# A change to a kernel

A Trainium2 kernel in raw Bass. Each change is traced through the code before it is run; then its result is given, and at the end why.

## The inputs

From the reference program:

~~~python
D_MODEL = 1024
BATCH = 1
SEQ = 512
DEPTH = 2
MLA_HEADS = 8
MLA_NOPE = 64
MLA_ROPE = 32
MLA_V = 64
Q_LORA = 256
KV_LORA = 256
DIFF_HEADS = 4
DIFF_D = 64
D_FF = 4 * D_MODEL
MLA_WIDTH = MLA_HEADS * MLA_V
DIFF_WIDTH = DIFF_HEADS * 2 * DIFF_D
D_MIX = MLA_WIDTH + DIFF_WIDTH
OFF_CQ = 0
OFF_CKV = OFF_CQ + Q_LORA
OFF_KR = OFF_CKV + KV_LORA
OFF_DQ = OFF_KR + MLA_ROPE
OFF_DK = OFF_DQ + DIFF_HEADS * 2 * DIFF_D
OFF_DV = OFF_DK + DIFF_HEADS * 2 * DIFF_D
P_IN = OFF_DV + DIFF_HEADS * 2 * DIFF_D
Q_BLOCK = 128
ROPE_THETA = 10000.0
EPS = 1e-6
SUBLN_EPS = 1e-5
kernel_name = "hybrid_mla_diffattn_alibi_encoder"
_drawn_inputs = setup_inputs
def setup_inputs(seed: int = 0) -> dict:
    key = jax.random.key(seed)
    ks = jax.random.split(key, 18)
    f32 = jnp.float32
    L = DEPTH
    def w(k, shape, fan_in):
        return jax.random.normal(k, shape, f32) * (fan_in ** -0.5)
    def gain(k, shape):
        return 1.0 + 0.01 * jax.random.normal(k, shape, f32)
    return {
        "x": jax.random.normal(ks[0], (BATCH, SEQ, D_MODEL), f32),
        "w_in": w(ks[1], (L, D_MODEL, P_IN), D_MODEL),
        "g_mix": gain(ks[2], (L, D_MODEL)),
        "g_q": gain(ks[3], (L, Q_LORA)),
        "g_kv": gain(ks[4], (L, KV_LORA)),
        "w_uq": w(ks[5], (L, Q_LORA, MLA_HEADS * (MLA_NOPE + MLA_ROPE)), Q_LORA),
        "w_ukv": w(ks[6], (L, KV_LORA, MLA_HEADS * (MLA_NOPE + MLA_V)), KV_LORA),
        "lam_q1": 0.1 * jax.random.normal(ks[7], (L, DIFF_D), f32),
        "lam_k1": 0.1 * jax.random.normal(ks[8], (L, DIFF_D), f32),
        "lam_q2": 0.1 * jax.random.normal(ks[9], (L, DIFF_D), f32),
        "lam_k2": 0.1 * jax.random.normal(ks[10], (L, DIFF_D), f32),
        "g_sub": gain(ks[11], (L, 2 * DIFF_D)),
        "w_out": w(ks[12], (L, D_MIX, D_MODEL), D_MIX),
        "g_mlp": gain(ks[13], (L, D_MODEL)),
        "w_up": w(ks[14], (L, D_MODEL, D_FF), D_MODEL),
        "w_down": w(ks[15], (L, D_FF, D_MODEL), D_FF),
        "g_final": gain(ks[16], (D_MODEL,)),
    }
def setup_inputs(seed=0):
    import zlib
    import numpy as np
    out = dict(_drawn_inputs(seed))
    spreads = {}
    factors = {'g_mix': 5.301,
     'g_q': 8.0,
     'g_kv': 8.0,
     'lam_q2': 4.606,
     'g_sub': 26.975,
     'g_mlp': 5.051,
     'g_final': 32.244}
    for name, (base, spread) in spreads.items():
        noise = np.random.default_rng([zlib.crc32(name.encode()), seed]).standard_normal(out[name].shape)
        drawn = base * np.exp(spread * noise) if base else spread * noise
        out[name] = __import__('jax').numpy.asarray(drawn.astype(out[name].dtype))
    for name, factor in factors.items():
        out[name] = (out[name] * factor).astype(out[name].dtype)
    return out
~~~

## The kernel

This version passes the check below. Parts that the changes do not touch are left out, as marked.

~~~python
import math
from contextlib import ExitStack
import concourse.bass as bass
from concourse import mybir
F32 = mybir.dt.float32
F32R = mybir.dt.float32r
ALU = mybir.AluOpType
ACT = mybir.ActivationFunctionType
AX_X = mybir.AxisListType.X
P = 128
SEQ, D_MODEL, DEPTH = 512, 1024, 2
KD = D_MODEL // P
TT = SEQ // P
MLA_HEADS, NOPE, ROPE, MLA_V = 8, 64, 32, 64
LORA = 256
KC = LORA // P
DIFF_HEADS, DIFF_D = 4, 64
D_FF = 4 * D_MODEL
QK = NOPE + ROPE
# ... lines 20 to 25 left out
EPS, SUBLN_EPS = 1e-6, 1e-5
ROPE_THETA = 10000.0
FC = 4
CHUNKS = D_FF // (FC * P)
BLK = 1024
NEGD = SEQ + (TT - 1) * P
C_TABQ, C_TABK, C_NEGD = 0, SEQ, 2 * SEQ
C_SIGN = C_NEGD + NEGD
C_INIT = C_SIGN + DEPTH
C_GSC = C_INIT + DEPTH
C_W = C_GSC + DEPTH
G_MIX, G_MLP = 0, DEPTH * KD
G_FINAL = 2 * DEPTH * KD
G_Q = G_FINAL + KD
G_KV = G_Q + DEPTH * KC
G_SUB = G_KV + DEPTH * KC
G_ROWS = G_SUB + DEPTH
# ... lines 43 to 45 left out
STEPS = DSTEPS + MSTEPS
LATENT_USES = ["cq0", "cq1", "ckv0", "ckv1", "kr"]
HEAD_USES = [f"{d}{g}" for g in range(DIFF_HEADS) for d in ("dk", "dq")]
FIRST_USES = HEAD_USES[:4]
# ... lines 50 to 53 left out
        for use in (f"dk{g}", f"dq{g}"):
# ... lines 55 to 57 left out
    for n, use in enumerate(("q0", "kp0", "v0", "v1", "v2", "q1", "v3")):
# ... lines 59 to 74 left out
FILL_USES = [u for n in range(STEPS) for u in ended(n)]
LAST_Q = f"q{MLA_HEADS - 1}"
HALVES = list(range(KD // 2, KD)) + list(range(KD // 2))
OUTM_USES = [f"outm{j}" for j in HALVES]
# ... lines 79 to 85 left out
MLP_USES = [f"{kind}{c}_{i}" for kind, c in mlp_order() for i in range(FC if kind == "up" else KD)]
EARLY_USES = LATENT_USES + FIRST_USES + FILL_USES
# ... lines 88 to 94 stand in the diff
BANK_USES = [0] * 4
for u in USES:
    NTH[u] = BANK_USES[BANK[u]]
    BANK_USES[BANK[u]] += 1
MISC = ["mix_c", "mix_b", "q_c", "q_b", "kv_c", "kv_b"]
# ... lines 100 to 102 left out
MISC_AT = {m: k for k, m in enumerate(MISC)}
BLOCKS = [(u, 0) for u in LATENT_USES] + [("dv", b) for b in range(TT)] + [(u, 0) for u in HEAD_USES]
# ... lines 105 to 108 left out
BLOCK_AT = {b: k for k, b in enumerate(BLOCKS)}
NBLK = len(BLOCKS)
STAGES = 2
RING = 4
SLOTS = RING + 1
OUTD_AT, OUTM_AT = BLOCK_AT[("outd", 0)], BLOCK_AT[("outm", 2)]
SLOT = [b % RING if b < OUTD_AT else
# ... lines 116 to 122 left out
    before = [a for a in range(b) if slots[a] == slots[b]]
# ... lines 124 to 127 left out
def trunk(nc, x, w_in, g_mix, g_q, g_kv, w_uq, w_ukv, lam_q1, lam_k1, lam_q2, lam_k2,
          g_sub, w_out, g_mlp, w_up, w_down, g_final, cst, out):
    at_byte = [16512]
    def place(name, shape, dt, at=None):
        size = 4 * int(math.prod(shape[1:]))
        if at is None:
            at = at_byte[0]
            at_byte[0] += -(-size // 32) * 32
        return nc.alloc_sbuf_tensor_at(name, shape, dt, offset=at)
# ... lines 137 to 139 left out
    region = at_byte[0]
# ... lines 141 to 147 left out
    kb = 1024
    v_pack = place("v_pack", [P, TT, MLA_HEADS, 2, MLA_V], F32R, region - 24 * kb)
    q_pack = place("q_pack", [P, 2, 2, SEQ], F32R, region + 16 * kb)
    k_pack = place("k_pack", [P, 4, 2, SEQ], F32R, region + 24 * kb)
# ... lines 152 to 157 stand in the diff
    stage = place("stage", [P, STAGES, BLK], F32)
    w_at = at_byte[0]
    w_hi = place("w_hi", [P, SLOTS, BLK], F32R)
# ... lines 161 to 163 left out
    scratch = at_byte[0] - 16 * kb
# ... lines 165 to 170 left out
    tmp_y = place("tmp_y", [P, 2, SEQ], F32)
    rb = place("rb", [P, SEQ], F32)
    krf = place("krf", [P, SEQ], F32)
    consts = place("consts", [P, C_W], F32)
    ident = place("ident", [P, P], F32)
    ones = place("ones", [P, P], F32)
# ... lines 177 to 179 left out
    rs = place("rs", [P, TT], F32)
    rs_mix = place("rs_mix", [P, TT], F32)
    g_rows = place("g_rows", [P, P], F32, region + 16 * kb)
    g_cols = place("g_cols", [P, G_ROWS], F32)
    gsl = place("gsl", [P, DEPTH], F32)
    lam_r = place("lam_r", [4, 2, DIFF_D], F32, region + 17 * kb)
    lam_s = place("lam_s", [4, 4], F32)
    lam_b = place("lam_b", [P, DEPTH], F32)
# ... lines 188 to 190 left out
    tabq = consts[:, C_TABQ:C_TABQ + SEQ]
    tabk = consts[:, C_TABK:C_TABK + SEQ]
    sign = consts[0:4, C_SIGN:C_SIGN + DEPTH]
# ... lines 194 to 199 stand in the diff
            per_layer[id(sem)] = per
            counters.append(sem)
            return sem
        def once(name):
            return ctx.enter_context(nc.semaphore(name))
        stage_full = [once(f"stage_full{s}") for s in range(STAGES)]
        w_hi_made, w_lo_made = counter("w_hi_made", NBLK), counter("w_lo_made", NBLK)
        proj_done = counter("proj_done", len(USES))
        bank_free = [counter(f"bank{b}_free", BANK_USES[b]) for b in range(4)]
        misc_done, misc_free = counter("misc_done", len(MISC)), counter("misc_free", len(MISC))
        u_hi_made, u_lo_made = counter("u_hi_made", 2 * KD), counter("u_lo_made", 2 * KD)
        sq_ready, ss_acc = counter("sq_ready", 2 * KD + 2 * KC), counter("ss_acc", 2 * KD + 2 * KC)
        pow_done, diag_ready = counter("pow_done", 4 + DIFF_HEADS), counter("diag_ready", 4 + DIFF_HEADS)
# ... lines 213 to 223 left out
        tr_done, pt_hi_made, pt_lo_made = (counter(n, STEPS) for n in ("tr_done", "pt_hi_made", "pt_lo_made"))
        o_half = counter("o_half", MLA_HEADS)
        o_hi_made, o_lo_made = counter("o_hi_made", KD), counter("o_lo_made", KD)
        hid_f, hid_hi_made, hid_lo_made = (counter(n, CHUNKS * FC) for n in ("hid_f", "hid_hi_made", "hid_lo_made"))
        chain_done = counter("chain_done", CHAIN)
# ... lines 229 to 235 stand in the diff
            return bank_free[BANK[use]]
        def read_out(l, use):
            return freed(use), val(freed(use), l, NTH[use] + 1)
        def taken(l, use):
            return freed(use), val(freed(use), l, NTH[use])
        def stream_ready(l, j):
            return read_out(l - 1, f"down{CHUNKS - 1}_{j}")
# ... lines 243 to 300 left out
        block = ctx.enter_context(nc.Block())
        @block.sync
# ... lines 303 to 313 stand in the diff
                    dst = stage[:, s, :]
                    if name == "dv":
# ... lines 316 to 333 left out
                    else:
# ... lines 335 to 337 left out
                            base = {"cq": OFF_CQ, "ckv": OFF_CKV, "dk": OFF_DK, "dq": OFF_DQ}[name[:-1]]
                            w, c0 = w_in, base + int(name[-1]) * P
# ... lines 340 to 348 stand in the diff
            nc.gpsimd.memset(ones[:, :], 1.0).then_inc(consts_made, 1)
            nc.gpsimd.memset(mhalf[:, :], -0.5).then_inc(consts_made, 1)
            pool.wait_ge(consts_made, 3)
            nc.gpsimd.affine_select(out=ident[:, :], in_=ident[:, :], compare_op=ALU.not_equal, fill=1.0,
                                    base=0, pattern=[[-1, P]], channel_multiplier=1).then_inc(consts_made, 1)
            def power(l, m, k, dst):
                pool.wait_ge(misc_free, val(misc_free, l, m + 1))
                nc.gpsimd.tensor_tensor(dst[:, :], rc[:, :], mhalf[:, :], ALU.pow).then_inc(pow_done, 1)
            for l in layers(pool):
                power(l, MISC_AT["mix_c"], 0, rs_mix)
                power(l, MISC_AT["q_c"], 1, rs)
                power(l, MISC_AT["kv_c"], 2, rs)
                for g in range(DIFF_HEADS):
                    power(l, MISC_AT[f"sub{g}_c"], 3 + g, rs)
                power(l, MISC_AT["mlp_c"], 3 + DIFF_HEADS, rs)
# ... lines 364 to 370 stand in the diff
            act.dma_start(g_rows[G_FINAL:G_FINAL + KD, :], g_final.rearrange("(t p) -> t p", p=P)).then_inc(g_in, 16)
            for side, (a, b) in enumerate(((lam_q1, lam_q2), (lam_k1, lam_k2))):
                act.dma_start(lam_r[0:2, side, :], a).then_inc(g_in, 16)
                act.dma_start(lam_r[2:4, side, :], b).then_inc(g_in, 16)
            act.wait_ge(lam_e, 1)
            nc.scalar.activation(lam_s[:, 1:2], lam_s[:, 0:1], ACT.Exp).then_inc(lam_e, 1)
            def split(l, b):
                s, r = SLOT[b], STAGE[b]
                act.wait_ge(*staged(l, b))
                act.wait_ge(*block_used(l, previous(b)))
                hi, st, parts = block_parts(b)
                for d, f, n in parts:
                    last = nc.scalar.activation(hi(w_hi, s)[:, :, d:d + n], st(r)[:, :, f:f + n], ACT.Copy)
                last.then_inc(w_hi_made, 1)
            def square(l, n, src):
                act.wait_ge(ss_acc, val(ss_acc, l, n - 1))
# ... lines 387 to 392 left out
            def t1(l, i):
                act.wait_ge(coef_ready, val(coef_ready, l, i + 1))
                t = 2 * (i % 3) + 1
                nc.scalar.activation(e_slot(t), e_slot(t), ACT.Copy, scale=coefs[:, t:t + 1]).then_inc(t1_ready, 1)
# ... lines 397 to 418 left out
            def gen(l, use):
# ... lines 420 to 425 left out
                elif use[0] == "v":
                    tt = int(use[1:])
# ... lines 428 to 430 left out
                elif use[0] == "k":
# ... lines 432 to 434 left out
                    if j == 1:
                        act.wait_ge(misc_done, val(misc_done, l, MISC_AT[f"pv{DIFF_HEADS - 1}"] + 1))
# ... lines 437 to 440 left out
                elif use[0] == "q":
# ... lines 442 to 444 left out
                    nc.scalar.activation(q_tile(hd)[0], tmp_y[0:QK, 0, :], ACT.Copy).then_inc(q_hi_made, 1)
            def pv_out(l, g):
                act.wait_ge(misc_done, val(misc_done, l, MISC_AT[f"pv{g}"] + 1))
                if g < DIFF_HEADS:
                    act.wait_ge(o_lo_made, val(o_lo_made, l, g))
                    nc.scalar.activation(tmp_s[:, 0, :], MISC_BANK[:, :], ACT.Copy)
                    nc.scalar.activation(tmp_s[:, 1, :], MISC_BANK[:, :], ACT.Square).then_inc(misc_free, 1)
                else:
                    act.wait_ge(misc_free, val(misc_free, l, MISC_AT[f"pv{g}"]))
                    nc.scalar.activation(tmp_s[0:MLA_V, 1, :], MISC_BANK[MLA_V:P, :], ACT.Copy).then_inc(o_half, 1)
            def o_split(l, n, t):
                if n < DIFF_HEADS:
                    act.wait_ge(misc_free, val(misc_free, l, MISC_AT[f"sub{n}_b"] + 1))
# ... lines 458 to 464 stand in the diff
                for j in range(KD):
                    act.wait_ge(*stream_ready(l, j))
                    if j == 0:
                        act.wait_ge(proj_done, val(proj_done, l - 1, USE[f"up{CHUNKS - 1}_{FC - 1}"] + 1))
# ... lines 469 to 474 stand in the diff
                        act.wait_ge(proj_done, val(proj_done, l, USE[use] + 1))
                        nc.scalar.activation(krf[0:2 * ROPE, :], bank[BANK[use]][2 * ROPE:4 * ROPE, :], ACT.Copy
                                             ).then_inc(kr_half, 1)
                    else:
                        act.wait_ge(*read_out(l, use))
# ... lines 480 to 487 stand in the diff
                    act.wait_ge(dv_done, val(dv_done, l, TT))
                    nc.scalar.activation(dv_hi[:, tt, :], DV_BANKS[tt][:, :], ACT.Copy, scale=rs_mix[:, tt:tt + 1]
                                         ).then_inc(dv_hi_made, 1)
                for use in FIRST_USES:
# ... lines 492 to 537 left out
                for j in HALVES[KD // 2:]:
                    act.wait_ge(proj_done, val(proj_done, l, USE[OUTM_USES[-1]] + 1))
# ... lines 540 to 543 left out
                for kind, c in mlp_order():
                    for i in range(FC):
# ... lines 546 to 550 left out
                        if kind == "up":
                            act.wait_ge(hid_f, val(hid_f, l, f + 1))
                            if i == 0:
                                if c >= 2:
                                    act.wait_ge(proj_done, val(proj_done, l, USE[f"down{c - 2}_{KD - 1}"] + 1))
                            nc.scalar.activation(hid_hi[:, c % 2, i, :], tmp_y[:, 1, :], ACT.Copy).then_inc(hid_hi_made, 1)
                            f += 1
# ... lines 558 to 563 stand in the diff
            def link(l, ins):
                chain[0] += 1
                ins.then_inc(chain_done, 1)
                dve.wait_ge(chain_done, val(chain_done, l, chain[0]))
            def split(l, b):
                s, r = SLOT[b], STAGE[b]
                dve.wait_ge(w_hi_made, val(w_hi_made, l, b + 1))
                if BLOCKS[b][0] == "kr":
                    dve.wait_ge(*block_used(l, previous(b)))
                hi, st, parts = block_parts(b)
                for d, f, n in parts:
                    dst = (hi(w_hi, s)[:, :, 2 * ROPE + d:2 * ROPE + d + n] if BLOCKS[b][0] == "kr"
                           else hi(w_lo, s)[:, :, d:d + n])
                    last = nc.vector.tensor_tensor(dst, st(r)[:, :, f:f + n],
                                                   hi(w_hi, s)[:, :, d:d + n].bitcast(F32), ALU.subtract)
                last.then_inc(w_lo_made, 1)
            def add_square(l, n, first):
                dve.wait_ge(sq_ready, val(sq_ready, l, n + 1))
                if first:
                    nc.vector.tensor_copy(ss[:, :], tmp_s[:, n % 2, :]).then_inc(ss_acc, 1)
                else:
                    dve.wait_ge(ss_acc, val(ss_acc, l, n))
                    nc.vector.tensor_tensor(ss[:, :], ss[:, :], tmp_s[:, n % 2, :], ALU.add).then_inc(ss_acc, 1)
            def stat_col(l, m, count, eps):
                dve.wait_ge(misc_done, val(misc_done, l, m + 1))
                nc.vector.tensor_scalar(rc[:, :], MISC_BANK[:, 0:TT], 1.0 / count, eps, ALU.mult, ALU.add
                                        ).then_inc(misc_free, 1)
            def stat_diag(l, k, src):
                dve.wait_ge(pow_done, val(pow_done, l, k + 1))
                for tt in range(TT):
                    last = nc.vector.tensor_scalar(diag[:, tt, :], ident[:, :], src[:, tt:tt + 1], None, ALU.mult)
                last.then_inc(diag_ready, 1)
            def stat_row(l, m, dst):
                dve.wait_ge(misc_done, val(misc_done, l, m + 1))
                nc.vector.tensor_copy(dst, MISC_BANK[:, :]).then_inc(misc_free, 1)
                dve.wait_ge(misc_free, val(misc_free, l, m + 1))
# ... lines 600 to 659 left out
            def gen_low(l, use):
# ... lines 661 to 667 left out
                elif use[0] == "v":
                    tt = int(use[1:])
# ... lines 670 to 680 left out
                elif use[0] == "q":
                    hd = int(use[1:])
                    dve.wait_ge(q_hi_made, val(q_hi_made, l, hd + 1))
                    nc.vector.tensor_tensor(q_tile(hd)[1], tmp_y[0:QK, 0, :], q_tile(hd)[0].bitcast(F32), ALU.subtract).then_inc(q_lo_made, 1)
# ... lines 685 to 688 left out
            def pv_out(l, g):
# ... lines 690 to 693 left out
                nc.vector.tensor_tensor(tmp_s[p:p + MLA_V, 0, :], MISC_BANK[0:MLA_V, :], tmp_s[0:MLA_V, 1, :], ALU.add
                                        ).then_inc(misc_free, 1)
            def stream_low(l, k, j):
                dve.wait_ge(u_hi_made, val(u_hi_made, l, KD + k + 1))
# ... lines 698 to 704 stand in the diff
                    dve.wait_ge(gt_done, 1)
                    nc.vector.tensor_copy(g_cols[:, :], bank[6][:, 0:G_ROWS]).then_inc(gt_copied, 1)
# ... lines 707 to 723 stand in the diff
                    dve.wait_ge(u_hi_made, val(u_hi_made, l, j + 1))
                    nc.vector.scalar_tensor_tensor(out=u_low(j), in0=h[:, j, :], scalar=cols(g_cols, G_MIX + j, l, KD),
# ... lines 726 to 731 stand in the diff
                for k, use in enumerate(LATENT_USES):
                    b = bank[BANK[use]]
                    dve.wait_ge(proj_done, val(proj_done, l, USE[use] + 1))
                    if use != "kr":
                        nc.vector.tensor_tensor(e_t[:, k, :], b[:, :], rb[:, :], ALU.mult).then_inc(freed(use), 1)
                        if use == "cq1":
# ... lines 738 to 743 stand in the diff
                                                ).then_inc(freed(use), 1)
                        dve.wait_ge(*read_out(l, use))
                        link(l, nc.vector.tensor_tensor(krf[0:2 * ROPE, :], krf[0:2 * ROPE, :], ck[0:2 * ROPE, :], ALU.mult))
# ... lines 747 to 777 stand in the diff
                for tt in range(TT):
                    dve.wait_ge(dv_hi_made, val(dv_hi_made, l, tt + 1))
                    nc.vector.scalar_tensor_tensor(out=dv_lo[:, tt, :], in0=DV_BANKS[tt][:, :], scalar=rs_mix[:, tt:tt + 1],
                                                   in1=dv_hi[:, tt, :].bitcast(F32), op0=ALU.mult, op1=ALU.subtract
                                                   ).then_inc(dv_lo_made, 1)
# ... lines 783 to 788 stand in the diff
                        lo_pt(l, n - 3)
                    if 0 < n <= DSTEPS:
# ... lines 791 to 858 left out
                for kind, c in mlp_order():
                    for i in range(FC):
                        if kind == "up":
# ... lines 862 to 865 left out
                            dve.wait_ge(*read_out(l, use))
# ... lines 867 to 870 left out
                        else:
                            for j in (2 * i, 2 * i + 1):
                                use = f"down{c}_{j}"
                                dve.wait_ge(proj_done, val(proj_done, l, USE[use] + 1))
# ... lines 875 to 878 left out
                        elif l + 1 < DEPTH:
                            split(l + 1, b + RING - NBLK)
                        b += 1
                        if kind == "up":
                            dve.wait_ge(hid_hi_made, val(hid_hi_made, l, f))
                            nc.vector.tensor_tensor(hid_lo[:, c % 2, i, :], tmp_y[:, 1, :], hid_hi[:, c % 2, i, :].bitcast(F32),
                                                    ALU.subtract).then_inc(hid_lo_made, 1)
                assert chain[0] == CHAIN, chain[0]
# ... lines 887 to 907 stand in the diff
                for t, ((a_hi, a_lo), (b_hi, b_lo)) in enumerate(terms):
                    for m, (a, b) in enumerate(((a_hi, b_hi), (a_hi, b_lo), (a_lo, b_hi))):
                        mm = nc.tensor.matmul(acc, a, b, start=first and t == 0 and m == 0,
                                              stop=last and t == len(terms) - 1 and m == 2)
                return mm
            def wtile(s, k, w=P):
                return w_hi[:, s, k * w:(k + 1) * w], w_lo[:, s, k * w:(k + 1) * w]
            def u(k):
                return u_hi[:, k, :], u_low(k)
            def stat_c(l, m, src=None):
                pe.wait_ge(misc_free, val(misc_free, l, m))
                for tt in range(TT):
                    mm = nc.tensor.matmul(MISC_BANK[:, tt:tt + 1], (ss[:, tt * P:(tt + 1) * P] if src is None
                                                                   else src[:, tt * P:(tt + 1) * P]),
                                          ones[:, 0:1], start=True, stop=True)
                mm.then_inc(misc_done, 1)
            def stat_b(l, m, k):
                pe.wait_ge(diag_ready, val(diag_ready, l, k + 1))
                pe.wait_ge(misc_free, val(misc_free, l, m))
                nc.tensor.matmul(MISC_BANK[:, :], ones[:, :], diag.rearrange("p t c -> p (t c)"), start=True, stop=True
                                 ).then_inc(misc_done, 1)
# ... lines 929 to 949 left out
            def turn(l, n):
# ... lines 951 to 956 left out
                for kt in range(TT):
                    mm = nc.tensor.transpose(TR_BANKS[n % 2][:, kt * P:(kt + 1) * P], e_slot(t)[:, kt * P:(kt + 1) * P],
                                             ident[:, :])
                mm.then_inc(tr_done, 1)
            def values(l, g):
# ... lines 962 to 973 left out
                for kt in range(TT):
                    for pt in (pt_hi, pt_lo):
                        mm = nc.tensor.matmul(MISC_BANK[:, :], v_pack[:, kt, hd, :, :].rearrange("p a c -> p (a c)"),
# ... lines 977 to 980 left out
            def head_sum(l, use, part):
                high, low = block_ready(l, BLOCK_AT[(use, 0)])
                pe.wait_ge(*high)
                pe.wait_ge(*low)
                pe.wait_ge(*taken(l, use))
                for t in part:
                    mm = three(bank[BANK[use]][:, :], [(wtile(SLOT[BLOCK_AT[(use, 0)]], t), u(t))], t == 0, t == KD - 1)
                if part[-1] == KD - 1:
                    mm.then_inc(proj_done, 1)
            def out_sum(l, use, part):
# ... lines 991 to 996 left out
                for t in part:
# ... lines 998 to 1000 left out
                    mm = three(bank[BANK[use]][:, :], [(w, o_tile(n))], t == 0, t == TT - 1)
                if part[-1] == TT - 1:
                    mm.then_inc(proj_done, 1)
            def latent_sum(l, use):
                pe.wait_ge(*taken(l, use))
                acc = bank[BANK[use]][:, :]
                i = int(use.lstrip("vqkp"))
                terms = []
                for k in range(KC):
# ... lines 1010 to 1017 left out
                    wv = [t[:, s, :] for t in (w_hi, w_lo)]
                    if use[0] == "k":
                        terms.append((tuple(w[:, i * P:(i + 1) * P] for w in wv), (c_hi[:, KC + k, :], c_lo[:, KC + k, :])))
                    else:
                        terms.append((tuple(c[:, KC + k, i * P:(i + 1) * P] for c in (c_hi, c_lo)),
                                      tuple(w[:, MLA_HEADS * NOPE:] for w in wv)))
                three(acc, terms, True, True).then_inc(proj_done, 1)
            pe.wait_ge(consts_made, 4)
# ... lines 1026 to 1071 stand in the diff
                    s = SLOT[BLOCK_AT[("dv", b)]]
                    for tt in range(TT):
                        for k in range(2):
                            kk = 2 * b + k
                            mm = three(DV_BANKS[tt][:, :], [((u(kk)[0][:, tt * P:(tt + 1) * P],
                                                              u(kk)[1][:, tt * P:(tt + 1) * P]),
# ... lines 1078 to 1090 stand in the diff
                    if n + 2 < DSTEPS:
                        scores_diff(l, n + 2, 0)
# ... lines 1093 to 1124 left out
                def up_sum(l, c, i, part):
# ... lines 1126 to 1130 left out
                    for k in part:
                        if c == 0:
                            pe.wait_ge(u_lo_made, val(u_lo_made, l, KD + k + 1))
                        mm = three(bank[BANK[use]][:, :], [(wtile(SLOT[BLOCK_AT[(f"up{c}", i)]], HALVES[k]), u(HALVES[k]))],
# ... lines 1135 to 1139 left out
                for i in range(FC - 1):
                    up_sum(l, 0, i, range(KD // 2, KD))
                    if i == 0:
                        pe.wait_ge(ss_acc, val(ss_acc, l, 2 * KD + 2 * KC))
# ... lines 1144 to 1147 left out
                for kind, c in mlp_order()[1:]:
                    for i in range(FC):
# ... lines 1150 to 1154 left out
                        pe.wait_ge(w_hi_made, val(w_hi_made, l, BLOCK_AT[key] + 1))
                        pe.wait_ge(w_lo_made, val(w_lo_made, l, BLOCK_AT[key] + 1))
                        for j in range(2):
                            use = f"down{c}_{2 * i + j}"
                            pe.wait_ge(*taken(l, use))
                            for t in range(FC):
                                if i == 0 and j == 0:
                                    pe.wait_ge(hid_lo_made, val(hid_lo_made, l, c * FC + t + 1))
                                w = tuple(x[:, s, t * 256 + j * P:t * 256 + (j + 1) * P] for x in (w_hi, w_lo))
# ... lines 1164 to 1181 stand in the diff
        "g_sub", "w_out", "g_mlp", "w_up", "w_down", "g_final"]
def shape_constants(np):
# ... lines 1184 to 1189 left out
    scale = f(QK ** -0.5)
# ... lines 1191 to 1219 left out
~~~

## The check

Each version is built for the chip and then run in the instruction-level simulator with its race detector on. The run must end, and the outputs must be finite and agree with the reference within bounds. A version can fail by a data race, a semaphore race, a deadlock, NaN or inf, wrong values, a read of memory that it has not written, or a refusal by the build. The simulator fills memory that was never written with NaN and refuses most reads of bytes that still belong to an earlier tile.

## Change 1, to the kernel above

~~~diff
--- before.py
+++ after.py
@@ -88,7 +88,7 @@
 USES = EARLY_USES + OUTM_USES + MLP_USES
 USE = {u: k for k, u in enumerate(USES)}
 BANK = {}
-for names, banks in ((EARLY_USES, (0, 1)), (OUTM_USES + MLP_USES, (0, 1, 2, 3))):
+for names, banks in ((LATENT_USES, (0, 1, 2, 3)), (FIRST_USES + FILL_USES, (1, 0)), (OUTM_USES + MLP_USES, (0, 1, 2, 3))):
     for k, u in enumerate(names):
         BANK[u] = banks[k % len(banks)]
 NTH = {}
@@ -152,6 +152,7 @@
     hid_hi = place("hid_hi", [P, 2, FC, SEQ], F32R, region + 16 * kb)
     hid_lo = place("hid_lo", [P, 2, FC, SEQ], F32R, region + 32 * kb)
     xin = place("xin", [P, TT, D_MODEL], F32, region)
+    gh = place("gh", [P, KD, SEQ], F32, region - 32 * kb)
     yout = place("yout", [P, TT, D_MODEL], F32, region + 32 * kb)
     c_hi = place("c_hi", [P, 2 * KC, SEQ], F32R)
     c_lo = place("c_lo", [P, 2 * KC, SEQ], F32R)
@@ -194,6 +195,7 @@
     with ExitStack() as ctx:
         bank = [ctx.enter_context(nc.psum_tensor(f"bank{b}", [P, SEQ], F32)) for b in range(8)]
         MISC_BANK, SC_BANKS, TR_BANKS, DV_BANKS = bank[5], bank[2:5], bank[6:8], [bank[2], bank[3], bank[6], bank[7]]
+        Y_BANKS = ([bank[b] for b in (4, 6, 7, 0)], [bank[b] for b in (1, 2, 3, 5)])
         per_layer, counters = {}, []
         def counter(name, per):
             sem = ctx.enter_context(nc.semaphore(name))
@@ -229,7 +231,7 @@
         c_in, x_in, g_in, consts_made = once("c_in"), once("x_in"), once("g_in"), once("consts_made")
         xt_done, gt_done, gt_copied = once("xt_done"), once("gt_done"), once("gt_copied")
         lam_e, lam_m, lam_done = once("lam_e"), once("lam_m"), once("lam_done")
-        y_ready, yt_done, y_copied, y_out = once("y_ready"), once("yt_done"), once("y_copied"), once("y_out")
+        gh_made, yt_done, y_left, y_right, y_out = (once(n) for n in ("gh_made", "yt_done", "y_left", "y_right", "y_out"))
         def val(sem, l, k):
             return (l + 1) * per_layer[id(sem)] + k
         def freed(use):
@@ -303,11 +305,13 @@
         def _(sp):
             for sem in counters:
                 sp.sem_inc(sem, per_layer[id(sem)] - (2 if any(sem is f for f in bank_free[0:4]) else 0))
-            for j in range(2):
-                sp.dma_start(xin[:, :, j * SEQ:(j + 1) * SEQ],
-                             x[0].rearrange("(t p) d -> p t d", p=P)[:, :, j * SEQ:(j + 1) * SEQ]).then_inc(x_in, 16)
+            for j in range(KD // 2):
+                sp.dma_start(xin[:, :, j * 2 * P:(j + 1) * 2 * P],
+                             x[0].rearrange("(t p) d -> p t d", p=P)[:, :, j * 2 * P:(j + 1) * 2 * P]).then_inc(x_in, 16)
             for l in layers(sp):
                 for b, (name, i) in enumerate(BLOCKS):
+                    if l == 0 and b == 2:
+                        sp.dma_start(consts[:, :], cst).then_inc(c_in, 16)
                     s, last = STAGE[b], previous(b, STAGE)
                     sp.wait_ge(w_hi_made, val(w_hi_made, l, last + 1))
                     sp.wait_ge(w_lo_made, val(w_lo_made, l, last + 1))
@@ -340,9 +344,11 @@
                         src = w[l].rearrange("(k p) m -> p k m", p=P)[:, :, c0:c0 + P]
                         dst = dst.rearrange("p (k m) -> p k m", k=KD)
                     sp.dma_start(dst, src).then_inc(stage_full[s], 16)
-            sp.wait_ge(y_copied, KD)
-            sp.dma_start(out[0].rearrange("(t p) d -> p t d", p=P), yout[:, :, :]).then_inc(y_out, 16)
-            sp.wait_ge(y_out, 16)
+            for tt in range(TT):
+                sp.wait_ge(y_left, tt + 1)
+                sp.wait_ge(y_right, tt + 1)
+                sp.dma_start(out[0, tt * P:(tt + 1) * P, :], yout[:, tt, :]).then_inc(y_out, 16)
+            sp.wait_ge(y_out, 16 * TT)
         @block.gpsimd
         def _(pool):
             nc.gpsimd.memset(ident[:, :], 0.0).then_inc(consts_made, 1)
@@ -364,7 +370,6 @@
             power(DEPTH, 0, 0, rs)
         @block.scalar
         def _(act):
-            act.dma_start(consts[:, :], cst).then_inc(c_in, 16)
             for w, r0, n in ((g_mix, G_MIX, DEPTH * KD), (g_mlp, G_MLP, DEPTH * KD), (g_q, G_Q, DEPTH * KC),
                              (g_kv, G_KV, DEPTH * KC), (g_sub, G_SUB, DEPTH)):
                 act.dma_start(g_rows[r0:r0 + n, :], w.rearrange("l (t p) -> (l t) p", p=P)).then_inc(g_in, 16)
@@ -458,7 +463,10 @@
                 else:
                     act.wait_ge(misc_free, val(misc_free, l, MISC_AT[f"pv{2 * n - DIFF_HEADS + 1}"] + 1))
                 nc.scalar.activation(t[0], tmp_s[:, 0, :], ACT.Copy).then_inc(o_hi_made, 1)
-            for b in range(RING):
+            for j in range(1, KD, 2):
+                act.wait_ge(xt_done, j + 1)
+                nc.scalar.activation(h[:, j, :], bank[j % 4][:, :], ACT.Copy).then_inc(bank_free[j % 4], 1)
+            for b in range(2):
                 split(0, b)
             act.wait_ge(gt_copied, 1)
             for l in layers(act):
@@ -469,6 +477,9 @@
                     nc.scalar.activation(u_hi[:, j, :], h[:, j, :], ACT.Copy, scale=cols(g_cols, G_MIX + j, l, KD)
                                          ).then_inc(u_hi_made, 1)
                     square(l, j, h[:, j, :])
+                if l == 0:
+                    for b in range(2, RING):
+                        split(0, b)
                 for k, use in enumerate(LATENT_USES):
                     split(l, k + RING)
                     if use == "kr":
@@ -480,8 +491,8 @@
                         square(l, KD + k, e_t[:, k, :])
                 for b in range(TT):
                     split(l, BLOCK_AT[("dv", b)] + RING)
-                    if b in (1, 2):
-                        for i in (0, 1) if b == 1 else (2, 3):
+                    if b in (2, 3):
+                        for i in (0, 1) if b == 2 else (2, 3):
                             act.wait_ge(c_ready, val(c_ready, l, i + 1))
                             nc.scalar.activation(c_hi[:, i, :], e_t[:, i, :], ACT.Copy).then_inc(c_hi_made, 1)
                 for tt in range(TT):
@@ -558,6 +569,13 @@
             for j in range(KD):
                 act.wait_ge(*stream_ready(DEPTH, j))
                 square(DEPTH, j, h[:, j, :])
+                nc.scalar.activation(gh[:, j, :], h[:, j, :], ACT.Copy, scale=g_cols[:, G_FINAL + j:G_FINAL + j + 1]
+                                     ).then_inc(gh_made, 1)
+            act.wait_ge(pow_done, val(pow_done, DEPTH, 1))
+            for tt in range(TT):
+                act.wait_ge(yt_done, tt + 1)
+                nc.scalar.activation(yout[:, tt, D_MODEL // 2:], Y_BANKS[1][tt][:, :], ACT.Copy, scale=rs[:, tt:tt + 1]
+                                     ).then_inc(y_right, 1)
         @block.vector
         def _(dve):
             chain = [0]
@@ -698,7 +716,7 @@
                 nc.vector.scalar_tensor_tensor(out=u_low(j), in0=h[:, j, :], scalar=cols(g_cols, G_MLP + j, l, KD),
                                                in1=u_hi[:, j, :].bitcast(F32), op0=ALU.mult, op1=ALU.subtract
                                                ).then_inc(u_lo_made, 1)
-            for j in range(KD):
+            for j in range(0, KD, 2):
                 dve.wait_ge(xt_done, j + 1)
                 nc.vector.tensor_copy(h[:, j, :], bank[j % 4][:, :]).then_inc(bank_free[j % 4], 1)
                 if j == 0:
@@ -707,17 +725,8 @@
             dve.wait_ge(g_in, 160)
             nc.vector.tensor_tensor_reduce(lam_r[:, 0, :], lam_r[:, 0, :], lam_r[:, 1, :], 1.0, 0.0, ALU.mult, ALU.add,
                                            lam_s[:, 0:1]).then_inc(lam_e, 1)
-            for b in range(RING):
+            for b in range(2):
                 split(0, b)
-            dve.wait_ge(c_in, 16)
-            dve.wait_ge(lam_e, 2)
-            nc.vector.tensor_scalar(lam_s[:, 2:2 + DEPTH], sign, lam_s[:, 1:2], None, ALU.mult).then_inc(lam_m, 1)
-            dve.wait_ge(lam_m, 2)
-            nc.vector.tensor_tensor(lam_b[:, :], bank[7][:, 0:DEPTH], consts[:, C_INIT:C_INIT + DEPTH], ALU.add
-                                    ).then_inc(lam_done, 1)
-            nc.vector.tensor_tensor(gsl[:, :], g_cols[:, G_SUB:G_SUB + DEPTH], consts[:, C_GSC:C_GSC + DEPTH], ALU.mult
-                                    ).then_inc(lam_done, 1)
-            dve.wait_ge(lam_done, 2)
             for l in layers(dve):
                 chain[0] = 0
                 for j in range(KD):
@@ -726,6 +735,9 @@
                                                    in1=u_hi[:, j, :].bitcast(F32), op0=ALU.mult, op1=ALU.subtract
                                                    ).then_inc(u_lo_made, 1)
                     add_square(l, j, j == 0)
+                if l == 0:
+                    for b in range(2, RING):
+                        split(0, b)
                 stat_col(l, MISC_AT["mix_c"], D_MODEL, EPS)
                 stat_diag(l, 0, rs_mix)
                 stat_row(l, MISC_AT["mix_b"], rb[:, :])
@@ -738,6 +750,15 @@
                             add_square(l, KD, True)
                             add_square(l, KD + 1, False)
                     else:
+                        stat_col(l, MISC_AT["q_c"], LORA, EPS)
+                        add_square(l, KD + 2, True)
+                        add_square(l, KD + 3, False)
+                        stat_diag(l, 1, rs)
+                        if l == 0:
+                            dve.wait_ge(c_in, 16)
+                            dve.wait_ge(lam_e, 2)
+                            nc.vector.tensor_scalar(lam_s[:, 2:2 + DEPTH], sign, lam_s[:, 1:2], None, ALU.mult
+                                                    ).then_inc(lam_m, 1)
                         link(l, nc.vector.tensor_tensor(ck[0:2 * ROPE, :], tabk[0:2 * ROPE, :], rb[0:2 * ROPE, :], ALU.mult))
                         dve.wait_ge(kr_half, val(kr_half, l, 1))
                         nc.vector.tensor_tensor(krf[0:2 * ROPE, :], b[0:2 * ROPE, :], krf[0:2 * ROPE, :], ALU.add
@@ -747,31 +768,25 @@
                         link(l, nc.vector.tensor_copy(ck[0:ROPE, :], krf[ROPE:2 * ROPE, :]))
                         nc.vector.tensor_tensor(krf[NOPE:QK, :], krf[0:ROPE, :], ck[0:ROPE, :], ALU.add
                                                 ).then_inc(kr_ready, 1)
-                    if use == "ckv1":
-                        stat_col(l, MISC_AT["q_c"], LORA, EPS)
-                        add_square(l, KD + 2, True)
-                        add_square(l, KD + 3, False)
-                        stat_diag(l, 1, rs)
                     split(l, k + RING)
                 for b in range(TT):
-                    if b == 0:
+                    if b == 1:
                         stat_row(l, MISC_AT["q_b"], rb_c[:, :])
                         for t in range(KC):
                             nc.vector.scalar_tensor_tensor(out=e_t[:, t, :], in0=e_t[:, t, :],
                                                            scalar=cols(g_cols, G_Q + t, l, KC), in1=rb_c[:, :],
                                                            op0=ALU.mult, op1=ALU.mult).then_inc(c_ready, 1)
-                    if b == 1:
                         stat_col(l, MISC_AT["kv_c"], LORA, EPS)
                         stat_diag(l, 2, rs)
-                    if b == 2:
+                    if b == 3:
                         stat_row(l, MISC_AT["kv_b"], rb_c[:, :])
                         for t in range(KC, 2 * KC):
                             nc.vector.scalar_tensor_tensor(out=e_t[:, t, :], in0=e_t[:, t, :],
                                                            scalar=cols(g_cols, G_KV + t - KC, l, KC), in1=rb_c[:, :],
                                                            op0=ALU.mult, op1=ALU.mult).then_inc(c_ready, 1)
                     split(l, BLOCK_AT[("dv", b)] + RING)
-                    if b in (1, 2):
-                        for t in (0, 1) if b == 1 else (2, 3):
+                    if b in (2, 3):
+                        for t in (0, 1) if b == 2 else (2, 3):
                             dve.wait_ge(c_hi_made, val(c_hi_made, l, t + 1))
                             nc.vector.tensor_tensor(c_lo[:, t, :], e_t[:, t, :], c_hi[:, t, :].bitcast(F32), ALU.subtract
                                                     ).then_inc(c_lo_made, 1)
@@ -783,6 +798,13 @@
                 for use in FIRST_USES:
                     gen(l, use)
                     gen_low(l, use)
+                if l == 0:
+                    dve.wait_ge(lam_m, 2)
+                    nc.vector.tensor_tensor(lam_b[:, :], bank[7][:, 0:DEPTH], consts[:, C_INIT:C_INIT + DEPTH], ALU.add
+                                            ).then_inc(lam_done, 1)
+                    nc.vector.tensor_tensor(gsl[:, :], g_cols[:, G_SUB:G_SUB + DEPTH], consts[:, C_GSC:C_GSC + DEPTH], ALU.mult
+                                            ).then_inc(lam_done, 1)
+                    dve.wait_ge(lam_done, 2)
                 for n in range(STEPS + 5):
                     read_pt, last_tile = 3 <= n < STEPS + 3, (n - 3) % TT == TT - 1
                     if read_pt and last_tile:
@@ -887,21 +909,11 @@
             for j in range(KD):
                 add_square(DEPTH, j, j == 0)
             stat_col(DEPTH, 0, D_MODEL, EPS)
-            stat_diag(DEPTH, 0, rs)
-            stat_row(DEPTH, 1, rb[:, :])
-            for j in range(KD):
-                if j >= 2:
-                    dve.wait_ge(yt_done, j - 1)
-                nc.vector.scalar_tensor_tensor(out=tmp_y[:, j % 2, :], in0=h[:, j, :],
-                                               scalar=g_cols[:, G_FINAL + j:G_FINAL + j + 1],
-                                               in1=rb[:, :], op0=ALU.mult, op1=ALU.mult).then_inc(y_ready, 1)
-                if j:
-                    dve.wait_ge(yt_done, j)
-                    nc.vector.tensor_copy(yout[:, :, (j - 1) * P:j * P], bank[(j - 1) % 4].rearrange("p (t c) -> p t c", t=TT)
-                                          ).then_inc(y_copied, 1)
-            dve.wait_ge(yt_done, KD)
-            nc.vector.tensor_copy(yout[:, :, (KD - 1) * P:], bank[(KD - 1) % 4].rearrange("p (t c) -> p t c", t=TT)
-                                  ).then_inc(y_copied, 1)
+            dve.wait_ge(pow_done, val(pow_done, DEPTH, 1))
+            for tt in range(TT):
+                dve.wait_ge(yt_done, tt + 1)
+                nc.vector.tensor_scalar(yout[:, tt, 0:D_MODEL // 2], Y_BANKS[0][tt][:, :], rs[:, tt:tt + 1], None, ALU.mult
+                                        ).then_inc(y_left, 1)
         @block.tensor
         def _(pe):
             def three(acc, terms, first, last):
@@ -1026,46 +1038,41 @@
             pe.wait_ge(g_in, 160)
             nc.tensor.transpose(bank[6][:, 0:G_ROWS], g_rows[0:G_ROWS, :], ident[0:G_ROWS, 0:G_ROWS]).then_inc(gt_done, 1)
             for j in range(KD):
-                pe.wait_ge(x_in, 32)
+                pe.wait_ge(x_in, 16 * (j // 2 + 1))
                 if j >= 4:
                     pe.wait_ge(bank_free[j % 4], val(bank_free[j % 4], -1, -1 + BANK_USES[j % 4]))
                 for tt in range(TT):
                     mm = nc.tensor.transpose(bank[j % 4][:, tt * P:(tt + 1) * P], xin[:, tt, j * P:(j + 1) * P], ident[:, :])
                 mm.then_inc(xt_done, 1)
-            pe.wait_ge(lam_m, 1)
-            nc.tensor.matmul(bank[7][:, 0:DEPTH], ones[0:4, :], lam_s[:, 2:2 + DEPTH], start=True, stop=True
-                             ).then_inc(lam_m, 1)
             for l in layers(pe):
-                for k, use in enumerate(LATENT_USES):
+                for use in ("cq0", "cq1"):
                     pe.wait_ge(w_hi_made, val(w_hi_made, l, BLOCK_AT[(use, 0)] + 1))
                     pe.wait_ge(w_lo_made, val(w_lo_made, l, BLOCK_AT[(use, 0)] + 1))
                     pe.wait_ge(*taken(l, use))
-                    acc = bank[BANK[use]][:, :]
-                    s = SLOT[k]
-                    if use == "kr":
-                        for t in range(KD):
-                            for m in range(2):
-                                mm = nc.tensor.matmul(acc, w_hi[:, s, t * P:(t + 1) * P], u(t)[m],
-                                                      start=(t == 0 and m == 0), stop=(t == KD - 1 and m == 1))
-                    else:
-                        for t in range(KD):
-                            if k == 0:
-                                pe.wait_ge(u_lo_made, val(u_lo_made, l, t + 1))
-                            mm = three(acc, [(wtile(s, t), u(t))], t == 0, t == KD - 1)
-                    mm.then_inc(proj_done, 1)
-                    if use == "cq0":
-                        pe.wait_ge(ss_acc, val(ss_acc, l, KD))
-                        stat_c(l, MISC_AT["mix_c"])
-                    if use == "cq1":
-                        stat_b(l, MISC_AT["mix_b"], 0)
-                    if use == "ckv1":
-                        pe.wait_ge(ss_acc, val(ss_acc, l, KD + 2))
-                        stat_c(l, MISC_AT["q_c"])
-                    if use == "kr":
-                        stat_b(l, MISC_AT["q_b"], 1)
+                for t in range(KD):
+                    pe.wait_ge(u_lo_made, val(u_lo_made, l, t + 1))
+                    for use in ("cq0", "cq1"):
+                        mm = three(bank[BANK[use]][:, :], [(wtile(SLOT[BLOCK_AT[(use, 0)]], t), u(t))], t == 0, t == KD - 1)
+                        if t == KD - 1:
+                            mm.then_inc(proj_done, 1)
+                pe.wait_ge(ss_acc, val(ss_acc, l, KD))
+                stat_c(l, MISC_AT["mix_c"])
+                head_sum(l, "ckv0", range(KD))
+                stat_b(l, MISC_AT["mix_b"], 0)
+                head_sum(l, "ckv1", range(KD))
+                pe.wait_ge(w_hi_made, val(w_hi_made, l, BLOCK_AT[("kr", 0)] + 1))
+                pe.wait_ge(w_lo_made, val(w_lo_made, l, BLOCK_AT[("kr", 0)] + 1))
+                pe.wait_ge(*taken(l, "kr"))
+                for t in range(KD):
+                    for m in range(2):
+                        mm = nc.tensor.matmul(bank[BANK["kr"]][:, :], w_hi[:, SLOT[BLOCK_AT[("kr", 0)]], t * P:(t + 1) * P],
+                                              u(t)[m], start=(t == 0 and m == 0), stop=(t == KD - 1 and m == 1))
+                mm.then_inc(proj_done, 1)
+                pe.wait_ge(ss_acc, val(ss_acc, l, KD + 2))
+                stat_c(l, MISC_AT["q_c"])
                 pe.wait_ge(pt_lo_made, val(pt_lo_made, l, 0))
-                for b in range(2, 4):
-                    pe.wait_ge(bank_free[b], val(bank_free[b], l, 0))
+                pe.wait_ge(*read_out(l, "ckv0"))
+                pe.wait_ge(*read_out(l, "ckv1"))
                 for b in range(TT):
                     pe.wait_ge(w_hi_made, val(w_hi_made, l, BLOCK_AT[("dv", b)] + 1))
                     pe.wait_ge(w_lo_made, val(w_lo_made, l, BLOCK_AT[("dv", b)] + 1))
@@ -1078,13 +1085,18 @@
                                                              wtile(s, k, SEQ))], kk == 0, kk == KD - 1)
                     mm.then_inc(dv_done, 1)
                     if b == 0:
+                        stat_b(l, MISC_AT["q_b"], 1)
                         pe.wait_ge(ss_acc, val(ss_acc, l, KD + 4))
                         stat_c(l, MISC_AT["kv_c"])
-                    if b == 1:
+                    if b == 2:
                         stat_b(l, MISC_AT["kv_b"], 2)
                 for use in FIRST_USES:
                     head_sum(l, use, range(KD))
                 pe.wait_ge(dv_lo_made, val(dv_lo_made, l, TT))
+                if l == 0:
+                    pe.wait_ge(lam_m, 1)
+                    nc.tensor.matmul(bank[7][:, 0:DEPTH], ones[0:4, :], lam_s[:, 2:2 + DEPTH], start=True, stop=True
+                                     ).then_inc(lam_m, 1)
                 for m in range(4):
                     scores_diff(l, m // 2, m % 2)
                 for n in range(STEPS + 1):
@@ -1164,18 +1176,20 @@
                                 mm = three(bank[BANK[use]][:, :], [(w, (hid_hi[:, c % 2, t, :], hid_lo[:, c % 2, t, :]))],
                                            t == 0, t == FC - 1)
                             mm.then_inc(proj_done, 1)
+            for b in range(4):
+                pe.wait_ge(bank_free[b], val(bank_free[b], DEPTH, 0))
+            for j in range(KD // 2):
+                pe.wait_ge(gh_made, j + 1)
+                for tt in range(TT):
+                    nc.tensor.transpose(Y_BANKS[0][tt][:, j * P:(j + 1) * P], gh[:, j, tt * P:(tt + 1) * P], ident[:, :])
             pe.wait_ge(ss_acc, val(ss_acc, DEPTH, KD))
             stat_c(DEPTH, 0)
-            stat_b(DEPTH, 1, 0)
-            for j in range(KD):
-                pe.wait_ge(y_ready, j + 1)
-                if j < 4:
-                    pe.wait_ge(bank_free[j], val(bank_free[j], DEPTH, 0))
-                else:
-                    pe.wait_ge(y_copied, j - 3)
-                for tt in range(TT):
-                    mm = nc.tensor.transpose(bank[j % 4][:, tt * P:(tt + 1) * P], tmp_y[:, j % 2, tt * P:(tt + 1) * P],
-                                             ident[:, :])
+            pe.wait_ge(misc_free, val(misc_free, DEPTH, 1))
+            pe.wait_ge(gh_made, KD)
+            for tt in range(TT):
+                for j in range(KD // 2):
+                    mm = nc.tensor.transpose(Y_BANKS[1][tt][:, j * P:(j + 1) * P],
+                                             gh[:, KD // 2 + j, tt * P:(tt + 1) * P], ident[:, :])
                 mm.then_inc(yt_done, 1)
 OUT_SPLITS = dict(zip((19, 29, 37, 39, 41, 43, 45, 48), range(OUTD_AT, OUTM_AT + TT)))
 _INS = ["x", "w_in", "g_mix", "g_q", "g_kv", "w_uq", "w_ukv", "lam_q1", "lam_k1", "lam_q2", "lam_k2",
~~~

### Trace

1. The diff, in order.
   - Bank table: latent uses go round banks 0-3, first and fill uses round (1, 0).
   - New `gh` in SBUF at `region - 32 * kb`; new `Y_BANKS` over all eight PSUM banks.
   - Semaphores: `y_ready` and `y_copied` go; `gh_made`, `y_left`, `y_right` come.
   - SP: `x` load becomes four DMAs; the `consts` load moves from ACT to SP at block 2; the output leaves as four DMAs.
   - ACT: copies the odd `h[:, j, :]` out of banks 1 and 3, splits two blocks early and two later, converts `c_hi` one block later, makes `gh` and the right half of `yout`.
   - DVE: copies only the even `h[:, j, :]`; lambda and `gsl` work moves into layer 0; the q statistics move to `kr`; the tail writes the left half of `yout`.
   - PE: per-pair `x_in` waits, interleaved cq0/cq1, `head_sum` for ckv, moved statistics, lambda matmul moved, new tail.

2. Bank table. cq0, cq1, ckv0, ckv1, kr get banks 0, 1, 2, 3, 0. dk0 gets 1 and dq0 gets 0, as in the old alternation. Banks 2 and 3 gain one use each per layer, and `counter(f"bank{b}_free", BANK_USES[b])` takes its length from the same table, so the extra release by `.then_inc(freed(use), 1)` is counted. OUTM plus MLP is 8 + 8·12 = 104 uses, a multiple of 4, so `down7_j` stays on bank j % 4. `stream_ready(0, j)` then needs B-1 for j < 4 and B for j ≥ 4, where B is that bank's `BANK_USES`. The count closes.

3. Start of the bank counters. SP gives each of `bank_free[0:4]` the value B-2. The eight input transposes use bank j % 4, so each bank is released twice: B-1, then B. PE at j ≥ 4 executes `pe.wait_ge(bank_free[j % 4], val(bank_free[j % 4], -1, -1 + BANK_USES[j % 4]))`, whose value is 0·B + B-1. One release is needed first. The releasers are now DVE for j = 0, 2, 4, 6 (banks 0, 2) and ACT for j = 1, 3, 5, 7 (banks 1, 3). Each counter has one releasing engine in this phase, so no release can stand in for another.

4. Does each engine reach its copies in time? The ACT stream from its start is: the `g_rows` and `lam_r` DMA issues, then `act.wait_ge(lam_e, 1)`, then `nc.scalar.activation(lam_s[:, 1:2], lam_s[:, 0:1], ACT.Exp).then_inc(lam_e, 1)`, then only function definitions up to the new `for j in range(1, KD, 2):`. The wait and the Exp stand at the block's own level, before `def split`. ACT therefore cannot copy j = 1 until `lam_e` is 1.

5. Who raises `lam_e` to 1? Apart from the Exp itself, the printed increment is DVE's `tensor_tensor_reduce(...)` with `.then_inc(lam_e, 1)`. It follows `dve.wait_ge(g_in, 160)`, which has the indentation of the enclosing block, after the loop `for j in range(0, KD, 2):`. Only the `gt_done` wait and the `g_cols` copy lie under `if j == 0:`. The line numbers run 704, 705, 706, 707 without a gap, so no lambda reduction comes earlier. DVE must finish j = 0, 2, 4, 6 first.

6. The loops by hand.
   - PE transposes j = 0, 1, 2, 3 into banks 0-3 after their `x_in` values 16, 16, 32, 32. `xt_done` reaches 4.
   - DVE, j = 0: `xt_done` ≥ 1 holds; it copies, and `bank_free[0]` becomes B-1. `gt_done` is already issued ahead of the transposes, so `g_cols` is copied.
   - DVE, j = 2: `xt_done` ≥ 3 holds; it copies, and `bank_free[2]` becomes B-1.
   - PE, j = 4: bank 0 needs B-1 and has it; `x_in` needs 48. `xt_done` becomes 5.
   - DVE, j = 4: `xt_done` ≥ 5 holds; it copies.
   - PE, j = 5: bank 1 needs B-1, but holds B-2. Only ACT's j = 1 copy adds to it here.
   - ACT stands at `lam_e` ≥ 1 with the value 0.
   - DVE, j = 6: needs `xt_done` ≥ 7, and the value is 5. The reduction that would raise `lam_e` stands behind this wait.

   The cycle is PE (`bank_free[1]`) → ACT (`lam_e`) → DVE (`xt_done`) → PE. In the old code DVE copied all eight tiles itself, so no bank release stood behind ACT's `lam_e` wait.

7. Can anything break the cycle? SP's initial increment of bank 1 is fixed at B-2. GPSIMD's printed prologue raises only `consts_made`. Waits sit in each engine's own stream; the Trainium skill ("PSUM — Partial Sum Buffer") calls the ScalarE and VectorE queues strict FIFO, and lets TensorE pull only weight loads ahead. ACT's j = 1 copy cannot overtake the Exp, and PE's j = 6 transposes cannot overtake j = 5. No timing changes this.

8. Lambda move, briefly. PE writes `bank[7]` after `dv_lo_made` reaches TT, so the dv reads of bank 7 are over. `lam_m` goes 1 by DVE, then 2 by PE, and DVE waits for 2. The later `turn` into bank 7 has its waits in left-out lines. `consts` is first needed at `kr`, where `dve.wait_ge(c_in, 16)` stands before `sign` and `tabk`.

9. Latent phase. ckv0 and ckv1 share physical banks 2 and 3 with the first dv banks; `pe.wait_ge(*read_out(l, "ckv0"))` and its twin require value (l+1)·B + 1, which DVE's `e_t` multiply supplies. kr waits for cq0's release on bank 0, which follows mix_b, already issued by PE. That part closes.

10. Tail. `Y_BANKS[0]` is banks 4, 6, 7, 0 and `Y_BANKS[1]` is 1, 2, 3, 5. Bank 5 is also `MISC_BANK`; `pe.wait_ge(misc_free, val(misc_free, DEPTH, 1))` waits for DVE's read of the statistic before bank 5 is overwritten. The two halves are evacuated by DVE and ACT from different banks. The placement of `gh` overlaps buffers in left-out lines, so its lifetime is not settled here, and it is not reached.

11. Weighing. The one certain fault is the three-engine cycle in the prologue, met on every schedule at PE's sixth input transpose, before any layer or tail access. Any doubt about `gh` placement or `turn` comes much later. The forecast is a deadlock, with PE at `bank_free[1]`, ACT at `lam_e` and DVE at `xt_done` ≥ 7.

Verdict before the run: it deadlocks (chance of passing: 2 in 100).

### Result

The version failed with a semaphore race.

~~~text
SemaphoreRace: PE (I-5531) waits for semaphore $153 x_in >= 16, which can be met by SP (I-153) (incremented it to 16) and also by SP (I-156) (incremented it to 64): on hardware the wait may pass after either.
~~~

## Trying a fix

The message says that PE's wait for `x_in` >= 16 can be met by SP's I-153, which brought the count to 16, or by SP's I-156, which brought it to 64. The diff issues four input DMAs that all add 16 to `x_in`, while PE waits for 16, 32, 48 and 64. DMAs are spread over engines and are not ordered, so 16 does not identify the first column pair. The old wait for 32 covered both of its DMAs. Each DMA needs its own semaphore; a single wait for 64 would undo the per-pair loading. `g_in` and `y_out` are awaited only at their totals. Separately, step 6 found the `lam_e` cycle: ACT's Exp must follow its odd copies, so that PE gets `bank_free[1]`.

~~~diff
--- before.py
+++ after.py
@@ -229,5 +229,6 @@
         hid_f, hid_hi_made, hid_lo_made = (counter(n, CHUNKS * FC) for n in ("hid_f", "hid_hi_made", "hid_lo_made"))
         chain_done = counter("chain_done", CHAIN)
-        c_in, x_in, g_in, consts_made = once("c_in"), once("x_in"), once("g_in"), once("consts_made")
+        c_in, g_in, consts_made = once("c_in"), once("g_in"), once("consts_made")
+        x_in = [once(f"x_in{j}") for j in range(KD // 2)]
         xt_done, gt_done, gt_copied = once("xt_done"), once("gt_done"), once("gt_copied")
         lam_e, lam_m, lam_done = once("lam_e"), once("lam_m"), once("lam_done")
@@ -308,5 +309,5 @@
             for j in range(KD // 2):
                 sp.dma_start(xin[:, :, j * 2 * P:(j + 1) * 2 * P],
-                             x[0].rearrange("(t p) d -> p t d", p=P)[:, :, j * 2 * P:(j + 1) * 2 * P]).then_inc(x_in, 16)
+                             x[0].rearrange("(t p) d -> p t d", p=P)[:, :, j * 2 * P:(j + 1) * 2 * P]).then_inc(x_in[j], 16)
             for l in layers(sp):
                 for b, (name, i) in enumerate(BLOCKS):
@@ -378,6 +379,4 @@
                 act.dma_start(lam_r[0:2, side, :], a).then_inc(g_in, 16)
                 act.dma_start(lam_r[2:4, side, :], b).then_inc(g_in, 16)
-            act.wait_ge(lam_e, 1)
-            nc.scalar.activation(lam_s[:, 1:2], lam_s[:, 0:1], ACT.Exp).then_inc(lam_e, 1)
             def split(l, b):
                 s, r = SLOT[b], STAGE[b]
@@ -467,4 +466,6 @@
                 act.wait_ge(xt_done, j + 1)
                 nc.scalar.activation(h[:, j, :], bank[j % 4][:, :], ACT.Copy).then_inc(bank_free[j % 4], 1)
+            act.wait_ge(lam_e, 1)
+            nc.scalar.activation(lam_s[:, 1:2], lam_s[:, 0:1], ACT.Exp).then_inc(lam_e, 1)
             for b in range(2):
                 split(0, b)
@@ -1039,5 +1040,5 @@
             nc.tensor.transpose(bank[6][:, 0:G_ROWS], g_rows[0:G_ROWS, :], ident[0:G_ROWS, 0:G_ROWS]).then_inc(gt_done, 1)
             for j in range(KD):
-                pe.wait_ge(x_in, 16 * (j // 2 + 1))
+                pe.wait_ge(x_in[j // 2], 16)
                 if j >= 4:
                     pe.wait_ge(bank_free[j % 4], val(bank_free[j % 4], -1, -1 + BANK_USES[j % 4]))
~~~

Each input semaphore has one DMA and one target of 16, so its wait names exactly one transfer. ACT's odd copies now need only `xt_done`, and DVE's even copies release the other banks, so all eight transposes finish before the Exp waits. Three more semaphores are allocated, and the total lies partly in left-out lines. The moved statistics, the reuse of bank 7 and the placement of `gh` have not run yet; these remain the main risk, though the printed orders close. Chance of passing: 77 in 100.

The patched version passed the check.

The run confirms that the two parts of the patch together pass the check; it was not run on a chip. Neither part ran alone, so the cycle is shown only by the code. The patch cures the fault and keeps the per-pair loading. It spends three more semaphores and puts the Exp behind ACT's odd copies. "ACT's Exp must follow its odd copies" is too strong: DVE's reduction ahead of its even copies would also break the cycle.

## Why change 1 failed

A semaphore counts up to 16 engines that finish independently, and two DMAs in flight on one semaphore can fill each other's count. The Trainium skill's page "DMA: Bandwidth & Descriptors" states this and asks for one semaphore per in-flight slot. Before the change, the wait for the full sum protected these lines. A chip would be harmed: the transposes could read stale bytes (not run).

The trace in hindsight. Step 6 is where it went wrong. It takes "their `x_in` values 16, 16, 32, 32" and later "`x_in` needs 48" as milestones of particular loads, which assumes completion in issue order. Step 3 asked whether one increment can stand in for another, but only for `bank_free`. The same question about `x_in` would have shown the race at j = 0, ahead of PE's wait at j = 5.

Step 11's "The one certain fault" is therefore false. The cycle of steps 4 to 7 does follow from the printed code, but the run stopped on the earlier race and never showed it. The patched version does not have it: `act.wait_ge(lam_e, 1)` and the Exp stand after ACT's odd copies, which therefore no longer wait for DVE's reduction.

To carry over. When one DMA is cut into several on the same semaphore, check every wait against the sum of all increments that may be in flight. A threshold below that sum identifies no particular load, so a load that is awaited separately while others are in flight needs its own semaphore, or the others must be issued only once that load has been waited for, by its reader or by the issuing engine.
